# A change to a kernel

A Trainium2 kernel in Tile. Each change is traced through the code before it is run; then its result is given, and at the end why.

## The inputs

From the reference program:

~~~python
D_MODEL = 1024
BATCH = 1
SEQ = 1024
DEPTH = 2
N_MEM = 256
D_MAIN = D_MODEL
N_POOL_GROUPS = 4
POOL_WINDOWS = (2, 4, 8, 16)
POOL_GROUP = D_MAIN // N_POOL_GROUPS
FOX_HEADS = 16
FOX_HEAD_DIM = D_MAIN // FOX_HEADS
MEM_HEADS = 4
MEM_HEAD_DIM = 128
D_MEM = MEM_HEADS * MEM_HEAD_DIM
D_MIX = D_MAIN + D_MEM
D_IN = 2 * D_MIX
N_A = DEPTH // 2
N_B = DEPTH - N_A
Q_BLOCK = 128
ALPHA = (2 * DEPTH) ** 0.25
BETA = (8 * DEPTH) ** -0.25
LN_EPS = 1e-5
kernel_name = "yoco_pool_fox_memory_deepnorm"
_drawn_inputs = setup_inputs
def setup_inputs(seed: int = 0) -> dict:
    key = jax.random.key(seed)
    ks = jax.random.split(key, 12)
    x = jax.random.normal(ks[0], (BATCH, SEQ, D_MODEL), jnp.float32)
    mem = jax.random.normal(ks[1], (BATCH, N_MEM, D_MODEL), jnp.float32)
    w_in = jax.random.normal(ks[2], (DEPTH, D_MODEL, D_IN), jnp.float32) * D_MODEL ** -0.5
    w_mem_kv = jax.random.normal(ks[3], (DEPTH, D_MODEL, 2 * D_MEM), jnp.float32) * D_MODEL ** -0.5
    w_out = jax.random.normal(ks[4], (DEPTH, D_MIX, D_MODEL), jnp.float32) * (D_MIX ** -0.5 * BETA)
    ln_g = 1.0 + 0.02 * jax.random.normal(ks[5], (DEPTH, D_MODEL), jnp.float32)
    ln_b = 0.02 * jax.random.normal(ks[6], (DEPTH, D_MODEL), jnp.float32)
    pool_w = jax.random.normal(ks[7], (N_A, N_POOL_GROUPS, POOL_GROUP, POOL_GROUP), jnp.float32) * POOL_GROUP ** -0.5
    pool_scale = 1.0 + 0.1 * jax.random.normal(ks[8], (N_A, D_MAIN), jnp.float32)
    w_kv_shared = jax.random.normal(ks[9], (D_MODEL, 2 * D_MAIN + FOX_HEADS), jnp.float32) * D_MODEL ** -0.5
    b_forget = jax.random.uniform(ks[10], (FOX_HEADS,), jnp.float32, 1.0, 5.0)
    return {"x": x, "mem": mem, "w_in": w_in, "w_mem_kv": w_mem_kv, "w_out": w_out,
            "ln_g": ln_g, "ln_b": ln_b, "pool_w": pool_w, "pool_scale": pool_scale,
            "w_kv_shared": w_kv_shared, "b_forget": b_forget}
def setup_inputs(seed=0):
    import zlib
    import numpy as np
    out = dict(_drawn_inputs(seed))
    spreads = {}
    factors = {'mem': 3.305,
     'w_mem_kv': 3.125,
     'pool_scale': 4.015,
     'b_forget': 22.04,
     'w_kv_shared': 3.273}
    for name, (base, spread) in spreads.items():
        noise = np.random.default_rng([zlib.crc32(name.encode()), seed]).standard_normal(out[name].shape)
        drawn = base * np.exp(spread * noise) if base else spread * noise
        out[name] = __import__('jax').numpy.asarray(drawn.astype(out[name].dtype))
    for name, factor in factors.items():
        out[name] = (out[name] * factor).astype(out[name].dtype)
    return out
~~~

## The kernel

This version passes the check below.

~~~python
from contextlib import ExitStack
from itertools import islice
import concourse.bass as bass
import concourse.tile as tile
from concourse import mybir
from concourse._compat import with_exitstack
from concourse.masks import make_identity
F32 = mybir.dt.float32
F32R = mybir.dt.float32r
BF16 = mybir.dt.bfloat16
F16 = mybir.dt.float16
I32 = mybir.dt.int32
AF = mybir.ActivationFunctionType
ALU = mybir.AluOpType
AX = mybir.AxisListType
P = 128
S = 1024
D = 1024
KT = D // P
ST = S // P
NH = 512
HEADS = 16
MH = 4
NMEM = 256
WINDOWS = (2, 4, 8, 16)
ALPHA = 4.0 ** 0.25
LN_EPS = 1e-5
MSCALE = 128.0 ** -0.5
NEG = -1.0e30
FW = 256 + HEADS
PE = mybir.EngineType.PE
FRAC = (0.4, 0.6)
LAG = 4
APART = 6 * NH
PSCALE = 2.0 ** 15
SHARE = (1,1,1,1,1,1,1,1)
class Fill:
    def __init__(self):
        self.units, self.left, self.due = [], 0, 0
    def add(self, units, cols):
        self.units.append(units)
        self.left += cols
    def pump(self, cols):
        self.due += cols
        while self.due > 0 and self.units:
            n = next(self.units[0], None)
            if n is None:
                self.units.pop(0)
            else:
                self.due -= n
                self.left -= n
        if not self.units:
            self.due = self.left = 0
def run(units):
    for _ in units:
        pass
@with_exitstack
def trunk_kernel(ctx, tc, x, xT, memT, win, wk, wv0, wv, wmk, wmv, wout, poolw, pscale, lng, lnb, bforget, out):
    nc = tc.nc
    const = ctx.enter_context(tc.tile_pool(name="const", bufs=1))
    pool = ctx.enter_context(tc.tile_pool(name="pool", bufs=2))
    small = ctx.enter_context(tc.tile_pool(name="small", bufs=4))
    psum = ctx.enter_context(tc.tile_pool(name="psum", bufs=2, space=bass.MemoryType.PSUM))
    for _ in range(4):
        nc.vector.memset(small.tile([P, 8], F32, tag="edge", name="edge"), 0.0)
    dram = ctx.enter_context(tc.tile_pool(name="dram", bufs=1, space=bass.MemoryType.DRAM))
    count, low = [0], [False]
    since = [0]
    warm = pool.tile([P, NH], BF16, tag="w", name="warm", bufs=6)
    nc.vector.memset(warm, 0.0)
    idle = psum.tile([P, NH], F32, tag="O", name="idle", bufs=1)
    for _ in range(9):
        nc.tensor.matmul(idle, warm[:, :P], warm, start=True, stop=True)
    def nm(tag):
        count[0] += 1
        return f"{tag}{count[0]}"
    def sb(shape, tag, bufs, dt=F32, where=None):
        return (where or pool).tile(shape, dt, tag=tag, name=nm(tag), bufs=bufs)
    def ps(shape, tag, bufs):
        return psum.tile(shape, F32, tag=tag, name=nm(tag), bufs=bufs)
    def G(shape=(P, S), dt=F32):
        return sb(list(shape), "G", 4, dt)
    def T(shape=(P, S), dt=F32R):
        return sb(list(shape), "T", 6, dt)
    def MK(shape, dt=F32R):
        return sb(list(shape), "MK", 4, dt)
    def raw(shape):
        return sb(list(shape), "raw", 3)
    def wt(shape):
        return sb(list(shape), "w", 6, F32R)
    def tiny(n, dt=F32):
        return small.tile([P, n], dt, tag=f"s{n}{dt}", name=nm("s"))
    def w_slots(tags, where):
        def tiles(k):
            tag, bufs = tags[k]
            if tag == "w":
                return [[wt([P, NH]) for _ in range(2)] for _ in range(2)]
            if tag == "MK":
                pair = [MK([P, 2, NH]) for _ in range(2)]
            elif tag == "PG":
                pair = [sb([P, 2, NH], "P", 4, F32R), sb([P, 2, NH], "G", 4, F32R)]
            else:
                pair = [sb([P, 2, NH], tag, bufs, F32R, where) for _ in range(2)]
            return [[t[:, j, :] for j in range(2)] for t in pair]
        return tiles
    def hi_lo(hi, lo, src):
        nc.scalar.copy(hi, src)
        nc.vector.tensor_tensor(lo, src, hi.bitcast(F32), ALU.subtract)
    def split_w(src_dram, shape):
        r = raw(shape)
        nc.sync.dma_start(r, src_dram)
        h, l = wt(shape), wt(shape)
        if low[0]:
            nc.gpsimd.tensor_scalar(h, r, 1.0, 1.0, ALU.mult, ALU.mult)
        else:
            nc.scalar.copy(h, r)
        (nc.gpsimd if low[0] else nc.vector).tensor_tensor(l, r, h.bitcast(F32), ALU.subtract)
        return h, l
    ident = const.tile([P, P], F32, name="ident")
    make_identity(nc, ident)
    invc = const.tile([P, 16], F32, name="invc")
    for t in range(16):
        nc.vector.memset(invc[:, t : t + 1], 1.0 / (t + 1))
    psc = const.tile([P, 8], F32, name="psc")
    pschalf = const.tile([P, 8], F32, name="pschalf")
    edge = const.tile([P, 40], F32, name="edge")
    nc.vector.memset(edge, 0.0)
    def mm3(acc, terms):
        for i, (a, b) in enumerate(terms):
            nc.tensor.matmul(acc, a, b, start=i == 0, stop=i == len(terms) - 1)
    def slab(pieces_dram, XH, XL, evac, banks=("pj", 3)):
        accs = [ps([P, NH], *banks) for _ in range(2)]
        for pc in range(2):
            ready = isinstance(pieces_dram, list)
            h, l = pieces_dram[pc] if ready else split_w(pieces_dram[pc], [P, 4, P])
            for n in range(2):
                for k in range(4):
                    kt = pc * 4 + k
                    for i, (a, b) in enumerate(((h, XH), (h, XL), (l, XH))):
                        nc.tensor.matmul(
                            accs[n], a[:, k, :], b[:, kt, n * NH : (n + 1) * NH],
                            start=kt == 0 and i == 0, stop=kt == KT - 1 and i == 2,
                        )
                        if kt == KT - 1 and i == 2:
                            evac(slice(n * NH, (n + 1) * NH), accs[n])
                        since[0] += NH
                        yield NH
    SLAB = 48 * NH
    def gate(acc, dst):
        nc.scalar.activation(dst, acc, AF.Tanh, scale=0.5)
        nc.vector.scalar_tensor_tensor(dst, dst, 1.0, acc, ALU.add, ALU.mult)
    def mem_kv(l):
        mh = [T([P, 4, NMEM]) for _ in range(2)]
        ml = [T([P, 4, NMEM]) for _ in range(2)]
        for q in range(4):
            r = raw([P, 2, NMEM])
            nc.sync.dma_start(r, memT[:, 2 * q : 2 * q + 2, :])
            hi_lo(mh[q // 2][:, 2 * (q % 2) : 2 * (q % 2) + 2, :], ml[q // 2][:, 2 * (q % 2) : 2 * (q % 2) + 2, :], r)
        kh, kl = MK([P, MH, NMEM]), MK([P, MH, NMEM])
        vh, vl = MK([P, 2, NH]), MK([P, 2, NH])
        for h in range(MH):
            acc = ps([P, NH], "pj", 3)
            for pc in range(2):
                a, b = split_w(wmk[l, h, pc], [P, 4, P])
                for k in range(4):
                    for i, (w, m) in enumerate(((a, mh), (a, ml), (b, mh))):
                        nc.tensor.matmul(
                            acc[:, :NMEM], w[:, k, :], m[pc][:, k, :],
                            start=pc == 0 and k == 0 and i == 0, stop=pc == 1 and k == 3 and i == 2,
                        )
            hi_lo(kh[:, h, :], kl[:, h, :], acc[:, :NMEM])
        accs = [ps([P, NH], "pj", 3) for _ in range(2)]
        for kt in range(KT):
            a, b = split_w(wmv[l, kt], [P, NH])
            for i, (m, w) in enumerate(((mh, a), (ml, a), (mh, b))):
                for mt in range(2):
                    nc.tensor.matmul(
                        accs[mt], m[kt // 4][:, kt % 4, mt * P : (mt + 1) * P], w,
                        start=kt == 0 and i == 0, stop=kt == KT - 1 and i == 2,
                    )
        for mt in range(2):
            hi_lo(vh[:, mt, :], vl[:, mt, :], accs[mt])
        return kh, kl, vh, vl
    def transposes(src, n, dst_h, dst_l, view=lambda t: t):
        for g in range((n + 3) // 4):
            m = min(4, n - 4 * g)
            t = ps([P, 4, P], "T", 2)
            for j in range(m):
                nc.tensor.transpose(t[:, j, :], src[:, (4 * g + j) * P : (4 * g + j + 1) * P], ident)
            hi_lo(dst_h(g, m), dst_l(g, m), view(t[:, :m, :]))
        since[0] = 0
    def gate_units(w_dram, dst, XH, XL):
        return slab(w_dram, XH, XL, lambda cols, acc: gate(acc, dst[:, cols]))
    def mem_attention(l, XH, XL, kv, qtile, ytile, yd):
        kh, kl, vh, vl = kv
        qs = []
        for h in range(MH):
            qh, ql = qtile(), qtile()
            run(slab(win[l, 8 + h], XH, XL, lambda cols, acc: hi_lo(qh[:, cols], ql[:, cols], acc)))
            qs.append((qh, ql))
        ys, gs = [ytile() for _ in range(MH)], [G() for _ in range(MH)]
        pt, fill = {}, Fill()
        for h in range(MH):
            fill.add(gate_units(win[l, 20 + h], gs[h], XH, XL), SLAB)
        def probs(i):
            p = sb([P, MH, NMEM], "P", 4)
            m, ms, sm, r = tiny(MH), tiny(MH), tiny(MH), tiny(MH)
            for hp in range(2):
                lg = ps([P, 2, NMEM], "L", 2)
                for j in range(2):
                    h = 2 * hp + j
                    qh, ql = (t[:, i * P : (i + 1) * P] for t in qs[h])
                    mm3(lg[:, j, :], ((qh, kh[:, h, :]), (qh, kl[:, h, :]), (ql, kh[:, h, :])))
                two = slice(2 * hp, 2 * hp + 2)
                nc.vector.tensor_reduce(m[:, two], lg, AX.X, ALU.max, negate=True)
                nc.vector.tensor_scalar(ms[:, two], m[:, two], MSCALE, None, ALU.mult)
                for j in range(2):
                    h = 2 * hp + j
                    nc.scalar.activation(
                        p[:, h, :], lg[:, j, :], AF.Exp, bias=ms[:, h : h + 1], scale=MSCALE, accum_out=sm[:, h : h + 1],
                    )
            nc.vector.reciprocal(r, sm)
            for h in range(MH):
                nc.vector.tensor_scalar(p[:, h, :], p[:, h, :], r[:, h : h + 1], 0.5, ALU.mult, ALU.mult)
            return p
        def turn(i, p):
            if i % 2 == 0:
                pt[i // 2] = [[T([P, 4, 2 * P]) for _ in range(2)] for _ in range(2)]
            th, tl = pt[i // 2]
            o = slice((i % 2) * P, (i % 2) * P + P)
            transposes(
                p.rearrange("p h m -> p (h m)"), 2 * MH, lambda g, m: th[g][:, :m, o], lambda g, m: tl[g][:, :m, o],
            )
        def values(c, h):
            acc = ps([P, 2 * P], "O", 1)
            terms = []
            for mt in range(2):
                a, b = vh[:, mt, h * P : (h + 1) * P], vl[:, mt, h * P : (h + 1) * P]
                th, tl = (t[h // 2][:, 2 * (h % 2) + mt, :] for t in pt[c])
                terms += [(a, th), (a, tl), (b, th)]
            mm3(acc, terms)
            nc.vector.tensor_copy(ys[h][:, c * 2 * P : (c + 1) * 2 * P], acc)
        last = None
        with tc.manual_schedule(engines={PE}):
            for t in range(ST + 2):
                part = fill.left / (5 * max(1, ST - t))
                if t < ST:
                    p = probs(t)
                fill.pump(part)
                for h in range(MH):
                    if t >= 3 and t % 2 == 1:
                        values((t - 3) // 2, h)
                    fill.pump(part if h < 3 else 0)
                if last is not None:
                    turn(t - 1, last)
                fill.pump(part)
                last = p if t < ST else None
                if t == ST - 1:
                    fill.pump(float("inf"))
        for h in range(MH):
            nc.vector.tensor_tensor(ys[h], ys[h], gs[h], ALU.mult)
            nc.sync.dma_start(yd[:, h, :], ys[h])
    def out_proj(l, wtile, yd, resid, XH, XL, dst):
        gb = []
        for v in (lng, lnb):
            t = sb([P, D], "P", 4)
            nc.sync.dma_start(t, v[l].partition_broadcast(P))
            gb.append(t)
        ws = [{}, {}]
        for kk in (4, 5, 0, 1, 2, 3):
            for nh in range(2):
                h, lo = wtile(len(ws[0]) + len(ws[1]))
                for j in range(2):
                    r = raw([P, NH])
                    nc.sync.dma_start(r, wout[l, nh, 2 * kk + j])
                    hi_lo(h[j], lo[j], r)
                ws[nh][kk] = (h, lo)
        for sp in range(ST // 2):
            accs = [[ps([P, NH], *bank) for _ in range(2)] for bank in (("pj", 3), ("L", 2))]
            for c in (2, 0, 1):
                src, yh, yl = T([P, 4, 2 * P], F32), T([P, 4, 2 * P]), T([P, 4, 2 * P])
                nc.sync.dma_start(src, yd[c, :, :, sp * 2 * P : (sp + 1) * 2 * P])
                hi_lo(yh, yl, src)
                for a in range(2):
                    for nh in range(2):
                        for k in range(4):
                            kt = 4 * c + k
                            wh, wl = (w[kt % 2] for w in ws[nh][kt // 2])
                            for i, (y, w) in enumerate(((yh, wh), (yh, wl), (yl, wh))):
                                nc.tensor.matmul(
                                    accs[a][nh], y[:, k, a * P : (a + 1) * P], w,
                                    start=kt == 8 and i == 0, stop=kt == 7 and i == 2,
                                )
            for a in range(2):
                s = 2 * sp + a
                rows = slice(s * P, (s + 1) * P)
                z = G()
                nc.sync.dma_start(z, resid[rows, :])
                stats = tiny(12)
                for nh in range(2):
                    zn = z[:, nh * NH : (nh + 1) * NH]
                    nc.vector.scalar_tensor_tensor(zn, zn, ALPHA, accs[a][nh], ALU.mult, ALU.add)
                    nc.vector.bn_stats(stats[:, 6 * nh : 6 * nh + 6], zn)
                mv, v, sd, r, t = tiny(2), tiny(1), tiny(1), tiny(1), tiny(1)
                nc.vector.bn_aggr(mv, stats.rearrange("p (a b) -> p a b", a=2))
                nc.vector.tensor_scalar(v, mv[:, 1:2], LN_EPS, None, ALU.add)
                nc.scalar.activation(sd, v, AF.Sqrt)
                nc.vector.reciprocal(r, sd)
                nc.vector.tensor_scalar(t, r, r, v, ALU.mult, ALU.mult)
                nc.vector.tensor_scalar(t, t, -0.5, 1.5, ALU.mult, ALU.add)
                nc.vector.tensor_tensor(r, r, t, ALU.mult)
                for cols in (slice(0, NH), slice(NH, D)) if s == ST - 1 else (slice(0, D),):
                    nc.vector.scalar_tensor_tensor(z[:, cols], z[:, cols], mv[:, 0:1], gb[0][:, cols], ALU.subtract, ALU.mult)
                for cols in (slice(0, NH), slice(NH, D)) if s == ST - 1 else (slice(0, D),):
                    nc.vector.scalar_tensor_tensor(z[:, cols], z[:, cols], r, gb[1][:, cols], ALU.mult, ALU.add)
                    nc.sync.dma_start(dst[rows, cols], z[:, cols])
                if XH is not None:
                    transposes(
                        z, KT,
                        lambda g, m: XH[:, 4 * g : 4 * g + m, rows], lambda g, m: XL[:, 4 * g : 4 * g + m, rows],
                    )
    XH, XL = (sb([P, KT, S], "A", 2, F32R) for _ in range(2))
    def load_x(kt, parts=1):
        r = T(dt=F32)
        for i in range(parts):
            cols = slice(i * S // parts, (i + 1) * S // parts)
            nc.sync.dma_start(r[:, cols], xT[kt, :, cols])
            hi_lo(XH[:, kt, cols], XL[:, kt, cols], r[:, cols])
    first = [[split_w(win[0, 0, 0], [P, 4, P])], []]
    load_x(0, 2)
    first[1].append(split_w(win[0, 1, 0], [P, 4, P]))
    for kt in range(1, 4):
        load_x(kt)
    for f in range(2):
        first[f].append(split_w(win[0, f, 1], [P, 4, P]))
    for kt in range(4, KT):
        load_x(kt)
    nc.sync.dma_start(psc, pscale)
    nc.vector.tensor_scalar(pschalf, psc, 0.5, None, ALU.mult)
    x1 = dram.tile([S, D], F32, name="x1")
    y0d = dram.tile([3, P, 4, S], F32, name="y0d")
    y1d = dram.tile([3, P, 4, S], F32, name="y1d")
    with tc.tile_pool(name="in0", bufs=1) as in0:
        def bt():
            return sb([P, S], "B", 8, F32R, in0)
        def pool_group(g):
            w = WINDOWS[g]
            pms = []
            for f in (2 * g, 2 * g + 1):
                u = sb([P, S], "P", 4)
                run(slab(
                    first[f] if g == 0 else win[0, f], XH, XL, lambda cols, acc: nc.scalar.copy(u[:, cols], acc),
                    ("L", 2) if f == 1 else ("pj", 3),
                ))
                cur, sh = u, 1
                while sh < w:
                    nxt = G()
                    nc.vector.tensor_tensor(nxt[:, sh:], cur[:, sh:], cur[:, : S - sh], ALU.add)
                    nc.vector.tensor_copy(nxt[:, :sh], cur[:, :sh])
                    cur, sh = nxt, 2 * sh
                pm = G()
                nc.vector.scalar_tensor_tensor(pm[:, w - 1 :], cur[:, w - 1 :], 1.0 / w, u[:, w - 1 :], ALU.mult, ALU.subtract)
                nc.vector.tensor_tensor(pm[:, : w - 1], cur[:, : w - 1], invc[:, : w - 1], ALU.mult)
                nc.vector.tensor_tensor(pm[:, : w - 1], pm[:, : w - 1], u[:, : w - 1], ALU.subtract)
                ph, pl = T(), T()
                hi_lo(ph, pl, pm)
                pms.append((ph, pl))
            r = raw([P, 2, 2 * P])
            nc.sync.dma_start(r, poolw[g])
            wh, wl = (MK([P, 2, 2 * P]) for _ in range(2))
            hi_lo(wh, wl, r)
            ys = []
            for f in (2 * g, 2 * g + 1):
                y = sb([P, S], "Y", 4, F32, in0)
                run(gate_units(win[0, 12 + f], y, XH, XL))
                ys.append(y)
            for d in range(2):
                f = 2 * g + d
                for n in range(2):
                    acc = ps([P, NH], "pj", 3)
                    terms = []
                    for ct in range(2):
                        a, b = wh[:, ct, d * P : (d + 1) * P], wl[:, ct, d * P : (d + 1) * P]
                        ph, pl = (t[:, n * NH : (n + 1) * NH] for t in pms[ct])
                        terms += [(a, ph), (a, pl), (b, ph)]
                    mm3(acc, terms)
                    yn = ys[d][:, n * NH : (n + 1) * NH]
                    nc.vector.scalar_tensor_tensor(yn, acc, pschalf[:, f : f + 1], yn, ALU.mult, ALU.mult)
                nc.sync.dma_start(y0d[f // 4, :, f % 4, :], ys[d])
        pool_group(0)
        kv = mem_kv(0)
        mem_attention(0, XH, XL, kv, bt, lambda: sb([P, S], "Y", 4, F32, in0), y0d[2])
        for g in range(1, 4):
            pool_group(g)
        XH1, XL1 = (sb([P, KT, S], "A", 2, F32R) for _ in range(2))
        wtags = [("MK", 4)] * 2 + [("W", 4)] * 2 + [("B", 8)] * 4 + [("Y", 4)] * 2 + [("PG", 0), ("w", 0)]
        out_proj(0, w_slots(wtags, in0), y0d, x, XH1, XL1, x1)
    XH, XL = XH1, XL1
    with tc.tile_pool(name="in1", bufs=1) as in1:
        def xy():
            return sb([P, S], "B", 10, F32R, in1)
        def vt(shape, dt=F32R):
            return sb(shape, "V", 4, dt, in1)
        kv = mem_kv(1)
        mem_attention(1, XH, XL, kv, xy, lambda: vt([P, S], F32), y1d[2])
        cumn = const.tile([P, ST * HEADS], F32, name="cumn")
        cumd = dram.tile([HEADS, S], F32, name="cumd")
        fg = G((P, 8, ST * HEADS))
        flog = fg[:, 0, :]
        def values_of(u):
            m, e, sc, un = (tiny(1) for _ in range(4))
            nc.vector.tensor_reduce(m, u, AX.X, ALU.max, apply_absolute_value=True)
            nc.vector.tensor_scalar(m, m, 2.0 ** -100, None, ALU.max)
            nc.vector.tensor_scalar(e.bitcast(I32), m.bitcast(I32), 0x7F800000, None, ALU.bitwise_and)
            nc.vector.reciprocal(sc, e)
            nc.vector.tensor_scalar(sc, sc, 2.0 ** 14, None, ALU.mult)
            un = unscale[:, len(done) : len(done) + 1]
            done.append(0)
            nc.vector.tensor_scalar(un, e, 2.0 ** -15 / PSCALE, None, ALU.mult)
            two = MK([P, ST, 2, P], F16)
            by_tile = u.rearrange("p (s t) -> p s t", s=ST)
            nc.scalar.activation(two[:, :, 0, :], by_tile, AF.Copy, scale=sc)
            nc.vector.scalar_tensor_tensor(two[:, :, 1, :], by_tile, sc, two[:, :, 0, :], ALU.mult, ALU.subtract)
            v = vt([P, 2, 2 * ST, 64], F16)
            for b in range(2):
                nc.sync.dma_start_transpose(v[:, b, :, :], two[64 * b : 64 * b + 64].rearrange("p s e t -> p (s e t)"))
            return v, un
        unscale, done = const.tile([P, 8], F32, name="unscale"), []
        toks, first_vs = [], []
        def v_turned():
            for pr in range(2):
                u = MK([P, S], F32)
                for g in range(2):
                    t = ps([P, 4, P], "T", 2)
                    for j in range(4):
                        nc.tensor.transpose(t[:, j, :], toks[g][:, j, pr * P : (pr + 1) * P], ident)
                    nc.scalar.copy(u[:, g * NH : (g + 1) * NH], t.rearrange("p s q -> p (s q)"))
                    yield
                first_vs.append(values_of(u))
        def v_first():
            wh, wl = [MK([P, 4, FW]) for _ in range(2)], [MK([P, 4, FW]) for _ in range(2)]
            toks.extend(T([P, 4, 2 * P], F32) for _ in range(2))
            for kt in range(KT):
                r = raw([P, FW])
                nc.sync.dma_start(r, wv0[kt // 2, :, kt % 2, :])
                hi_lo(wh[kt // 4][:, kt % 4, :], wl[kt // 4][:, kt % 4, :], r)
            for s in range(ST):
                acc = ps([P, NH], "pj", 3)
                for kt in range(KT):
                    a, b = XH[:, kt, s * P : (s + 1) * P], XL[:, kt, s * P : (s + 1) * P]
                    h, l = wh[kt // 4][:, kt % 4, :], wl[kt // 4][:, kt % 4, :]
                    for i, (u, w) in enumerate(((a, h), (a, l), (b, h))):
                        nc.tensor.matmul(acc[:, :FW], u, w, start=kt == 0 and i == 0, stop=kt == KT - 1 and i == 2)
                        yield FW
                nc.scalar.copy(toks[s // 4][:, s % 4, :], acc[:, : 2 * P])
                nc.vector.tensor_tensor(flog[:, s * HEADS : (s + 1) * HEADS], acc[:, 2 * P : FW], bfb, ALU.add)
        def forget_gates():
            n = ST * HEADS
            a, e, z, q, acc, lf, cum = (fg[:, j, :] for j in range(1, 8))
            lp = a
            nc.vector.tensor_scalar(a, flog, -1.0, None, ALU.mult)
            nc.vector.tensor_tensor(a, a, flog, ALU.max)
            nc.scalar.activation(e, a, AF.Exp, scale=-1.0)
            nc.vector.tensor_scalar(z, e, 2.0, None, ALU.add)
            nc.vector.reciprocal(z, z)
            nc.vector.tensor_tensor(z, z, e, ALU.mult)
            nc.vector.tensor_tensor(q, z, z, ALU.mult)
            nc.vector.tensor_scalar(acc, q, 1.0 / 17, 1.0 / 15, ALU.mult, ALU.add)
            for k in (13, 11, 9, 7, 5, 3, 1):
                nc.vector.tensor_tensor(acc, acc, q, ALU.mult)
                nc.vector.tensor_scalar(acc, acc, 1.0 / k, None, ALU.add)
            nc.vector.scalar_tensor_tensor(lp, acc, 2.0, z, ALU.mult, ALU.mult)
            nc.vector.tensor_scalar(lf, flog, 0.0, None, ALU.min)
            nc.vector.tensor_tensor(lf, lf, lp, ALU.subtract)
            tr = G((P, 2, P))
            tri, ones = tr[:, 0, :], tr[:, 1, :]
            nc.gpsimd.memset(ones, 1.0)
            nc.gpsimd.affine_select(tri, ones, [[1, P]], ALU.is_ge, 0.0, base=0, channel_multiplier=-1)
            yield
            ca = ps([P, 2 * P], "O", 1)
            nc.tensor.matmul(ca[:, :n], tri, lf, start=True, stop=False)
            for d in range(1, ST):
                nc.tensor.matmul(ca[:, d * HEADS : n], ones, lf[:, : n - d * HEADS], start=False, stop=d == ST - 1)
            nc.vector.tensor_copy(cum, ca[:, :n])
            nc.vector.tensor_scalar(cumn, cum, -1.0, None, ALU.mult)
            yield
            t = ps([P, 4, P], "T", 2)
            nc.tensor.transpose(t[:, 0, :], cum, ident)
            rows = tr[:, 0, :]
            nc.vector.tensor_copy(rows, t[:, 0, :])
            for i in range(ST):
                nc.sync.dma_start(cumd[:, i * P : (i + 1) * P], rows[i * HEADS : (i + 1) * HEADS, :])
            yield
        pairs = {}
        def qk_units(p):
            halves = (slice(0, 64), slice(64, P)), (slice(64, P), slice(0, 64))
            ks, ws = ([xy() for _ in range(2)] for _ in range(2))
            def k_evac(cols, acc):
                for t, w, (own, other) in zip(ks, ws, halves):
                    nc.scalar.copy(t[own, cols], acc[own, :])
                    nc.vector.tensor_tensor(t[other, cols], acc[own, :], t[own, cols].bitcast(F32), ALU.subtract)
                    for to, of in ((own, other), (other, own)):
                        nc.sync.dma_start(w[to, cols].bitcast(F32), t[of, cols].bitcast(F32))
            yield from slab(wk[p], XH, XL, k_evac)
            qs = [xy() for _ in range(2)]
            def q_evac(cols, acc):
                for t, (own, other) in zip(qs, halves):
                    nc.scalar.activation(t[own, cols], acc[own, :], AF.Copy, scale=-0.125)
                    nc.vector.scalar_tensor_tensor(
                        t[other, cols], acc[own, :], -0.125, t[own, cols].bitcast(F32), ALU.mult, ALU.subtract,
                    )
            yield from slab(win[1, p], XH, XL, q_evac)
            pairs[p] = list(zip(qs, ks, ws))
        def pair_units(p):
            if p >= 2:
                u = MK([P, S], F32)
                yield from slab(wv[p - 2], XH, XL, lambda cols, acc: nc.scalar.copy(u[:, cols], acc))
                vs = values_of(u)
            yield from qk_units(p)
            pairs[p].append(first_vs[p] if p < 2 else vs)
        def start_units(own, following):
            yield from islice(own, 48)
            yield from v_first()
            gates = forget_gates()
            next(gates)
            for _ in v_turned():
                yield from islice(own, 6)
            yield from own
            next(gates)
            yield from islice(following, 9)
            next(gates)
            yield from islice(following, 39)
        def forget_rows(hd):
            R = sb([P, S], "R", 2, F32, in1)
            nc.sync.dma_start(R, cumd[hd].partition_broadcast(P))
            return R
        def probs(hd, i, R, sums, behind):
            q, kx, ky = pairs[hd // 2][hd % 2]
            L = (i + 1) * P
            qs = slice(i * P, L)
            p = sb([P, S], "P", 4)
            nc.gpsimd.tensor_scalar(p[:, :L], R[:, :L], 1.0, cumn[:, i * HEADS + hd : i * HEADS + hd + 1], ALU.mult, ALU.add)
            nc.gpsimd.affine_select(p[:, qs], p[:, qs], [[-1, P]], ALU.is_ge, -NEG, base=0, channel_multiplier=1)
            m = tiny(2)
            top = -NEG
            parts = [(0, L)] if L <= NH else [(0, 384), (384, L)] if L == 640 else [(0, NH), (NH, L)]
            for n, (lo, up) in enumerate(parts):
                lg = ps([P, NH], "L", 2)[:, : up - lo]
                mm3(lg, ((q[:, qs], kx[:, lo:up]), (q[:, qs], ky[:, lo:up])))
                nc.vector.tensor_tensor_reduce(p[:, lo:up], lg, p[:, lo:up], 1.0, top, ALU.add, ALU.min, m[:, n : n + 1])
                top = m[:, n : n + 1]
            behind()
            es = []
            for n, (lo, up) in enumerate(parts):
                e = ps([P, NH], "T", 2)[:, : up - lo]
                nc.scalar.activation(
                    e, p[:, lo:up], AF.Exp, bias=top, scale=-1.0, accum_out=sums[:, n, hd % 2, i : i + 1],
                )
                es.append((lo, up, e))
            return hd, i, es, sums
        def halves(hd, i, es, sums):
            L, r = (i + 1) * P, tiny(1)
            one, two = (sums[:, n, hd % 2, i : i + 1] for n in range(2))
            if len(es) == 2:
                nc.vector.tensor_scalar(r, one, two, 1.0 / PSCALE, ALU.add, ALU.mult)
            else:
                nc.vector.tensor_scalar(r, one, 1.0 / PSCALE, None, ALU.mult)
            nc.vector.reciprocal(r, r)
            pair = sb([P, 2 * S], "P", 4, F16)
            for lo, up, e in es:
                nc.scalar.activation(pair[:, lo:up], e, AF.Copy, scale=r)
                nc.vector.scalar_tensor_tensor(pair[:, L + lo : L + up], e, r, pair[:, lo:up], ALU.mult, ALU.subtract)
            return hd, i, pair
        pt = {}
        def turn(hd, i, two):
            n = 2 * i + 2
            pt[hd, i] = T([P, 2 * ST, P], F16)
            nc.sync.dma_start_transpose(pt[hd, i][:, :n, :], two[:, : n * P])
        def values(hd, c, o):
            (v, _), b = pairs[hd // 2][2], hd % 2
            acc = ps([P, 2 * P], "O", 1)
            for i in (2 * c, 2 * c + 1):
                mm3(
                    acc[:, (i % 2) * P : (i % 2) * P + P],
                    [
                        (v[:, b, 2 * j : 2 * j + 2, :].rearrange("p e d -> p (e d)"), pt[hd, i][:, e * (i + 1) + j, :])
                        for j in range(i + 1) for e in range(2)
                    ],
                )
            own, other = slice(64 * b, 64 * b + 64), slice(64 - 64 * b, P - 64 * b)
            oc = o[own, c * 2 * P : (c + 1) * 2 * P]
            nc.scalar.copy(oc, acc[other, :])
            nc.vector.tensor_tensor(oc, acc[own, :], oc, ALU.add)
        bfb = const.tile([P, HEADS], F32, name="bfb")
        nc.sync.dma_start(bfb, bforget.partition_broadcast(P))
        def pair_out(pr, o, g):
            if g is not None:
                nc.vector.scalar_tensor_tensor(o, o, pairs[pr][2][1], g, ALU.mult, ALU.mult)
            else:
                nc.vector.tensor_scalar(o, o, pairs[pr][2][1], None, ALU.mult)
            nc.sync.dma_start(y1d[pr // 4, :, pr % 4, :], o)
        def late_gate(pr):
            o, g = sb([P, S], "R", 2, F32, in1), G()
            nc.sync.dma_start(o, y1d[pr // 4, :, pr % 4, :])
            yield from gate_units(win[1, 12 + pr], g, XH, XL)
            nc.gpsimd.tensor_tensor(o, o, g, ALU.mult)
            nc.sync.dma_start(y1d[pr // 4, :, pr % 4, :], o)
        def fox(following):
            fill, past, fresh = Fill(), [None] * LAG, [None]
            gs = {}
            def gate_ahead(pr):
                gs[pr] = G()
                fill.add(gate_units(win[1, 12 + pr], gs[pr], XH, XL), SLAB)
            for hd in range(HEADS + 1):
                pr, b = divmod(hd, 2)
                if hd < HEADS:
                    if b == 0:
                        o, sums = G(), sb([P, 4 * ST], "sums", 2, F32, small).rearrange("p (n b i) -> p n b i", n=2, b=2)
                        if 0 < pr < 7:
                            fill.add(pair_units(pr + 1), 3 * SLAB)
                        for ahead in {0: (0, 1), 2: (2,), 4: (4,), 7: (7,)}.get(pr, ()):
                            gate_ahead(ahead)
                        if pr == 0:
                            fill.add(following, SLAB)
                        for late in (3, 5, 6) if pr == 7 else ():
                            fill.add(late_gate(late), SLAB)
                    R = forget_rows(hd)
                for i in range(ST if hd < HEADS else LAG):
                    ahead = sum(SHARE[i:]) + (sum(SHARE) if b == 0 else 0) + (sum(SHARE[:LAG]) if pr == 7 else 0)
                    part = fill.left * SHARE[i] / (ahead if hd < HEADS else sum(SHARE[i:LAG]))
                    new, split = None, []
                    def behind():
                        if fresh[0]:
                            split.append(halves(*fresh[0]))
                            fresh[0] = None
                    if hd < HEADS:
                        new = (hd, i, o)
                        fresh[0] = probs(hd, i, R, sums, behind)
                    else:
                        behind()
                    fill.pump(part * FRAC[0])
                    for what in split:
                        turn(*what)
                    older = past[0]
                    if older and older[1] % 2:
                        values(older[0], older[1] // 2, older[2])
                        if older[0] % 2 and older[1] == ST - 1:
                            pair_out(older[0] // 2, older[2], gs.get(older[0] // 2))
                    fill.pump(part * (1 - FRAC[0]))
                    past = past[1:] + [new]
                if b and pr < 7 or hd == HEADS:
                    fill.pump(float("inf"))
        with tc.manual_schedule(engines={PE}):
            own, following = pair_units(0), pair_units(1)
            run(start_units(own, following))
            low[0] = True
            fox(following)
            low[0] = False
        wtags = [("MK", 4)] * 2 + [("V", 4)] + [("B", 10)] * 5 + [("R", 2), ("V", 4), ("PG", 0), ("w", 0)]
        out_proj(1, w_slots(wtags, in1), y1d, x1, None, None, out)
_INS = [
    "x", "xT", "memT", "win", "wk", "wv0", "wv", "wmk", "wmv", "wout", "poolw", "pscale", "lng", "lnb", "bforget",
]
_OUT = (S, D)
def _layout(x, mem, w_in, w_mem_kv, w_out, ln_g, ln_b, pool_w, pool_scale, w_kv_shared, b_forget):
    import numpy as np
    c = np.ascontiguousarray
    def slabs(w):
        n = w.shape[1] // P
        return c(w.reshape(2, 4, P, n, P).transpose(3, 0, 2, 1, 4))
    x2 = np.asarray(x)[0]
    w_in, w_mem_kv, w_out = np.asarray(w_in), np.asarray(w_mem_kv), np.asarray(w_out)
    wkv = np.asarray(w_kv_shared)
    vcols = wkv[:, D : 2 * D]
    first = np.concatenate([vcols[:, :256], wkv[:, 2 * D :]], axis=1)
    first = c(first.reshape(4, 2, P, FW).transpose(0, 2, 1, 3))
    return {
        "x": c(x2),
        "xT": c(x2.T.reshape(KT, P, S)),
        "memT": c(np.asarray(mem)[0].T.reshape(KT, P, NMEM).transpose(1, 0, 2)),
        "win": np.stack([slabs(w_in[l]) for l in range(2)]),
        "wk": slabs(wkv[:, :D]),
        "wv0": first,
        "wv": slabs(vcols)[2:],
        "wmk": np.stack([slabs(w_mem_kv[l][:, :512]) for l in range(2)]),
        "wmv": np.stack([c(w_mem_kv[l][:, 512:].reshape(KT, P, NH)) for l in range(2)]),
        "wout": np.stack([c(w_out[l].reshape(12, P, 2, NH).transpose(2, 0, 1, 3)) for l in range(2)]),
        "poolw": c(np.asarray(pool_w)[0].reshape(4, 2, P, 256).transpose(0, 2, 1, 3)),
        "pscale": c(np.asarray(pool_scale)[0].reshape(8, P).T),
        "lng": c(np.asarray(ln_g)),
        "lnb": c(np.asarray(ln_b)),
        "bforget": c(np.asarray(b_forget)),
    }
def kernel(**inputs):
    import numpy as _np
    import concourse.bacc as _bacc
    import concourse.tile as _tile
    from concourse import mybir as _mybir
    from concourse.bass_utils import run_bass_kernel_spmd as _run
    nc = _bacc.Bacc("TRN2", target_bir_lowering=False, num_devices=1, dynamic_dma_scratch_size=1024)
    laid = _layout(**inputs)
    arrays, args = {}, []
    for name in _INS:
        a = laid[name]
        arrays[f"in_{name}_dram"] = a
        args.append(nc.dram_tensor(f"in_{name}_dram", a.shape, _mybir.dt.from_np(a.dtype), kind="ExternalInput").ap())
    args.append(nc.dram_tensor("out_0_dram", _OUT, F32, kind="ExternalOutput").ap())
    with _tile.TileContext(nc) as tc:
        trunk_kernel(tc, *args)
    r = _run(nc, [arrays], core_ids=[0])
    return _np.asarray(r.results[0]["out_0_dram"]).reshape(1, S, D)
~~~

## The check

Each version is built for the chip and then run in the instruction-level simulator with its race detector on. The run must end, and the outputs must be finite and agree with the reference within bounds. A version can fail by a data race, a semaphore race, a deadlock, NaN or inf, wrong values, a read of memory that it has not written, or a refusal by the build. The simulator fills memory that was never written with NaN and refuses most reads of bytes that still belong to an earlier tile. Tile gives a tile its slot at its first write; tiles of one tag take their slots in the order in which the code first writes them, while other ready work may be reordered; a deadlock over slots is found when the kernel is built. The race detector takes semaphore waits and drains, with what follows from them, as order. Queue order serves between TensorE's matmuls and transposes, except in the row-tile case below; on another engine it does not order a compute instruction's write after an earlier compute instruction's read, whatever the distance. It also counts as data races, when nothing orders them, two engines on one PSUM bank and 32-partition quadrant, reads included; two matmuls from different row tiles of one tiling mode into one bank and quadrant; and two Pool instructions in which different Q7 cores both read or both write the same 16 partitions, the cores being counted from each operand's start partition. A wait on an engine's compute instruction covers its earlier compute instructions. Most reads of SBUF or PSUM bytes last written under another tensor's name are refused, padding included.

## Change 1, to the kernel above

~~~diff
--- before.py
+++ after.py
@@ -403,7 +403,6 @@
             return sb(shape, "V", 4, dt, in1)
         kv = mem_kv(1)
         mem_attention(1, XH, XL, kv, xy, lambda: vt([P, S], F32), y1d[2])
-        cumn = const.tile([P, ST * HEADS], F32, name="cumn")
         cumd = dram.tile([HEADS, S], F32, name="cumd")
         fg = G((P, 8, ST * HEADS))
         flog = fg[:, 0, :]
@@ -482,7 +481,6 @@
             for d in range(1, ST):
                 nc.tensor.matmul(ca[:, d * HEADS : n], ones, lf[:, : n - d * HEADS], start=False, stop=d == ST - 1)
             nc.vector.tensor_copy(cum, ca[:, :n])
-            nc.vector.tensor_scalar(cumn, cum, -1.0, None, ALU.mult)
             yield
             t = ps([P, 4, P], "T", 2)
             nc.tensor.transpose(t[:, 0, :], cum, ident)
@@ -539,15 +537,14 @@
             L = (i + 1) * P
             qs = slice(i * P, L)
             p = sb([P, S], "P", 4)
-            nc.gpsimd.tensor_scalar(p[:, :L], R[:, :L], 1.0, cumn[:, i * HEADS + hd : i * HEADS + hd + 1], ALU.mult, ALU.add)
-            nc.gpsimd.affine_select(p[:, qs], p[:, qs], [[-1, P]], ALU.is_ge, -NEG, base=0, channel_multiplier=1)
+            nc.gpsimd.affine_select(R[:, qs], R[:, qs], [[-1, P]], ALU.is_ge, -NEG, base=0, channel_multiplier=1)
             m = tiny(2)
             top = -NEG
             parts = [(0, L)] if L <= NH else [(0, 384), (384, L)] if L == 640 else [(0, NH), (NH, L)]
             for n, (lo, up) in enumerate(parts):
                 lg = ps([P, NH], "L", 2)[:, : up - lo]
                 mm3(lg, ((q[:, qs], kx[:, lo:up]), (q[:, qs], ky[:, lo:up])))
-                nc.vector.tensor_tensor_reduce(p[:, lo:up], lg, p[:, lo:up], 1.0, top, ALU.add, ALU.min, m[:, n : n + 1])
+                nc.vector.tensor_tensor_reduce(p[:, lo:up], lg, R[:, lo:up], 1.0, top, ALU.add, ALU.min, m[:, n : n + 1])
                 top = m[:, n : n + 1]
             behind()
             es = []
@@ -577,7 +574,7 @@
             pt[hd, i] = T([P, 2 * ST, P], F16)
             nc.sync.dma_start_transpose(pt[hd, i][:, :n, :], two[:, : n * P])
         def values(hd, c, o):
-            (v, _), b = pairs[hd // 2][2], hd % 2
+            (v, un), b = pairs[hd // 2][2], hd % 2
             acc = ps([P, 2 * P], "O", 1)
             for i in (2 * c, 2 * c + 1):
                 mm3(
@@ -589,16 +586,16 @@
                 )
             own, other = slice(64 * b, 64 * b + 64), slice(64 - 64 * b, P - 64 * b)
             oc = o[own, c * 2 * P : (c + 1) * 2 * P]
-            nc.scalar.copy(oc, acc[other, :])
-            nc.vector.tensor_tensor(oc, acc[own, :], oc, ALU.add)
+            nc.scalar.activation(oc, acc[other, :], AF.Copy, scale=un[own])
+            nc.vector.scalar_tensor_tensor(oc, acc[own, :], un[own], oc, ALU.mult, ALU.add)
         bfb = const.tile([P, HEADS], F32, name="bfb")
         nc.sync.dma_start(bfb, bforget.partition_broadcast(P))
-        def pair_out(pr, o, g):
-            if g is not None:
-                nc.vector.scalar_tensor_tensor(o, o, pairs[pr][2][1], g, ALU.mult, ALU.mult)
-            else:
-                nc.vector.tensor_scalar(o, o, pairs[pr][2][1], None, ALU.mult)
-            nc.sync.dma_start(y1d[pr // 4, :, pr % 4, :], o)
+        def pair_out(pr, c, o, g):
+            for k in {1: (3, 2, 1), 0: (0,)}.get(c, ()) if g is not None else ():
+                cols = slice(k * 2 * P, (k + 1) * 2 * P)
+                nc.gpsimd.tensor_tensor(o[:, cols], o[:, cols], g[:, cols], ALU.mult)
+            if c == 0:
+                nc.sync.dma_start(y1d[pr // 4, :, pr % 4, :], o)
         def late_gate(pr):
             o, g = sb([P, S], "R", 2, F32, in1), G()
             nc.sync.dma_start(o, y1d[pr // 4, :, pr % 4, :])
@@ -626,6 +623,7 @@
                             fill.add(late_gate(late), SLAB)
                     R = forget_rows(hd)
                 for i in range(ST if hd < HEADS else LAG):
+                    tile_of = ST - 1 - i
                     ahead = sum(SHARE[i:]) + (sum(SHARE) if b == 0 else 0) + (sum(SHARE[:LAG]) if pr == 7 else 0)
                     part = fill.left * SHARE[i] / (ahead if hd < HEADS else sum(SHARE[i:LAG]))
                     new, split = None, []
@@ -634,18 +632,18 @@
                             split.append(halves(*fresh[0]))
                             fresh[0] = None
                     if hd < HEADS:
-                        new = (hd, i, o)
-                        fresh[0] = probs(hd, i, R, sums, behind)
+                        new = (hd, tile_of, o)
+                        fresh[0] = probs(hd, tile_of, R, sums, behind)
                     else:
                         behind()
                     fill.pump(part * FRAC[0])
                     for what in split:
                         turn(*what)
                     older = past[0]
-                    if older and older[1] % 2:
+                    if older and older[1] % 2 == 0:
                         values(older[0], older[1] // 2, older[2])
-                        if older[0] % 2 and older[1] == ST - 1:
-                            pair_out(older[0] // 2, older[2], gs.get(older[0] // 2))
+                        if older[0] % 2:
+                            pair_out(older[0] // 2, older[1] // 2, older[2], gs.get(older[0] // 2))
                     fill.pump(part * (1 - FRAC[0]))
                     past = past[1:] + [new]
                 if b and pr < 7 or hd == HEADS:
~~~

### Trace

1. Hunks in order.
 - `cumn` (const tile, 512 B per partition) and its write go.
 - `probs` masks `R[:, qs]` in place (tag R, Pool) in place of building `p`; `tensor_tensor_reduce` reads `R[:, lo:up]` and becomes the first writer of `p` (tag P).
 - `values` multiplies by `un[own]` (a column of `unscale`) in both evacuation instructions of bank tag O.
 - `pair_out` takes `c`, multiplies column blocks by `g` on Pool and stores at `c == 0`.
 - `fox` walks tiles as `tile_of = ST - 1 - i` and triggers `values` on even tiles.

2. `cumn`. The removed term is `-cum` of the query. It sat on the partition, so it was constant along a row of logits. `top` is the row minimum over all parts, and the exponent is `exp(top - p)`, so a row constant cancels. Could the larger offsets lose precision? `b_forget` is drawn from 1 to 5 and multiplied by 22.04, giving 22 to 110. `flog` therefore stays well above zero at the projection's scale, the log gates are tiny, and `R` is small next to the logits. No other printed line reads `cumn`. `cum` still feeds the transpose into `cumd`.

3. In-place mask. Does a mask left by one tile poison another? First trip: tile 7, `L = 1024`, masks columns 896..1023 and reads 0..1023. Second: tile 6, `L = 896`, masks 768..895 and reads only 0..895. Middle: tile 3 masks 384..511 and reads 0..511. Last: tile 0 masks and reads 0..127. Each later tile reads only columns below every earlier mask, plus its own. With ascending order this would fail; descending closes it. `forget_rows(hd)` allocates and reloads `R` for every head, so nothing carries over.

4. Ordering on `R`. Tile 7's reduce (Vector) reads columns 512..1023, and then Pool writes 768..895 for tile 6. That is a write after a read across engines, on tracked tiles. Both go through Tile accesses of `R`, outside any critical section, so a wait is generated; the DMA fill is covered likewise. The cost is time only.

5. `p`. Who writes it before the exponent reads it? For `L = 1024` the parts are (0,512) and (512,1024); for 640, (0,384) and (384,640); for 128, (0,128). Each part is written by the reduce before `AF.Exp` reads `p[:, lo:up]`, and columns past `L` are never read. The reduce has one PSUM input, `lg`, and one SBUF input, `R`, which the Trainium skill's PSUM page allows (at most one tensor input from PSUM).

6. P slots. Four slots, in first-write order p(j), pair(j-1), p(j+1), pair(j). p(j+1) takes the slot of p(j-1), whose last readers are the exponents of trip j-1. pair(j) takes that of pair(j-2), released by the transposing DMA of trip j-1. Moving the first write of `p` from Pool to Vector makes Vector wait only on older trips. T banks: tile 7 takes two at once; `behind()` evacuates the previous tile's before the new `e` tiles are written. No cycle.

7. `values` trigger. Positions in a head are 0..7 with tiles 7..0. Entry position 1 is tile 6, even, so `values(c=3)` needs `pt` of tiles 6 and 7. It runs four trips later, at trip 5, when tiles down to position 4 have been turned. Position 7 is tile 0, c=0, handled at trip 3 of the next head. The trips match the old odd-tile ones, so `pt` (six T slots) stays at five live tiles: turn k needs the slot of k-6, released by trip k-1 at the latest, while the turn is at k+1. Likewise B, V and G tiles are released at the same trips as before.

8. `un[own]`. Is the scale on the right partition? `values_of` scales `u` by channel: head b's channel d is partition 64b+d. In `acc`, rows 0..63 are the e=0 half and 64..127 the e=1 half, both indexed by d, and they are summed into `o[own]`. So the factor for output row 64b+d is `un[64b+d]`, which is `un[own]`; both halves take it. `un` is a power of two: `e` keeps only exponent bits and the multiplier is 2^-30, so scaling before the add changes no rounding in the normal range. `unscale`'s column is written in `values_of`, before the pair is registered.

9. Operand rules. Activation reads `acc[other]` from PSUM with a scale pointer at `own`. For b=0 that is input partition 64, scale partition 0, output partition 0. Does the differing start matter? A pointer scalar is its own `[P, 1]` operand with its own start. The compiler restriction in the Trainium skill's VectorE page compares SBUF inputs of listed Vector instructions; it is not about this activation. The Vector instruction has `un[own]` and `oc` both starting at 64b, hence the same quadrant, and `acc` in PSUM. Legal on the printed evidence.

10. `pair_out`. Does `g` exist when Pool multiplies? For odd heads c=3 and c=2 give no blocks. c=1 comes at trip 1 of the next head and multiplies blocks 3, 2, 1; c=0 at trip 3 multiplies block 0, then stores. Each odd head with `pr < 7` ends in `pump(inf)`, so gates 0, 1, 2 and 4 are already traced. For pair 7, gate 7 heads a queue of four slabs; by the end of head 15 a share of 16/20 is pumped, 3.2 slabs, so gate 7 is done. No block is rewritten after its multiply: c=0 touches only columns 0..255.

11. Pairs 3, 5 and 6. `g` is None, so they store unscaled by a gate but already scaled by `un`; `late_gate` reloads and multiplies. Pair 6 stores at head 14, trip 3, when at most 0.8 slab is pumped; `late_gate(6)` starts after three slabs. The load is traced after the store.

12. Pool neighbours. `affine_select`, the weight splits and the new products all start at partition 0 over 128 partitions, so each Q7 core keeps its own 16 rows. None of them touches PSUM.

13. Weighing: no certain fault was found. The riskiest new access is the in-place mask of `R`, closed by `tile_of = ST - 1 - i` and the per-head reload; second is the scale pointer starting at another partition than its input. The forecast is that the version passes.

Verdict before the run: it passes the check (chance of passing: 87 in 100).

### Result

The version passed the check. It also gave the right result on a Trainium2 chip.

## Why change 1 passed

A near version read memory that it had not written, or went out of bounds:

~~~text
RuntimeError: Attempt to read data for sbuf tensor G1325_7389 (id: 977) accessed memory that's potentially conflicting with
  - G983_5889 (line 78, id: 758)
~~~

From that version to this one:

~~~diff
--- before.py
+++ after.py
@@ -592,6 +592,6 @@
         nc.sync.dma_start(bfb, bforget.partition_broadcast(P))
         def pair_out(pr, c, o, g):
-            cols = slice(c * 2 * P, (c + 1) * 2 * P)
-            if g is not None:
+            for k in {1: (3, 2, 1), 0: (0,)}.get(c, ()) if g is not None else ():
+                cols = slice(k * 2 * P, (k + 1) * 2 * P)
                 nc.gpsimd.tensor_tensor(o[:, cols], o[:, cols], g[:, cols], ALU.mult)
             if c == 0:
~~~

The place most easily broken is the read of the gate `g` in `pair_out`. Descending tiles run `values` for c=3 at trip 5 of the pair's odd head and c=2 at trip 7. The gate of pair 2 stands in `fill` behind `pair_units(3)`: three slabs, then one, spread over 16 trips. At trip 5 of head 5, 13.4 trip shares (3.35 slabs) have been pumped, about 17 of the gate's 48 units, while its halves are written only at units 36 and 48. At trip 7 it is 3.85 slabs, about 41 units, so columns 512..1023 are still unwritten.

The near version multiplied block `c` at once, so blocks 3 and 2 read columns of a G tile with no write behind them. As the check states, Tile gives a slot at the first write, so the bytes belonged to another tile. The message names two G tiles; that the read one is the gate of pair 2 is likely, not printed.

This version keeps it right with `{1: (3, 2, 1), 0: (0,)}.get(c, ())`. c=1 falls in trip 1 of the next head, after `if b and pr < 7 or hd == HEADS: fill.pump(float("inf"))`. Pair 7 gets no such pump after head 15, but its gate heads the queue and 3.2 slabs are pumped by then.

The trace in hindsight. Step 10 decided it: it asked whether `g` exists when Pool multiplies, and closed that with the deferral to c=1, the `pump(inf)` and the 16/20 share of four slabs, which recounts to 3.2. It did not work out that a multiply at c=3 would have come too early for pair 2, and step 13 ranked other accesses as riskier than this one. Steps 7, 10 and 11 recount correctly: trip 5, then 1 and 3 of the next head, and 0.68 slab at the store of pair 6, within "at most 0.8 slab". The result, with the chip run, settles step 9's doubt about a scale pointer that starts at another partition than its input.

To carry over. When a change reverses the tile order or consumes a result in earlier pieces, recount by trip how far the background filler has issued each producer. Here the columns of a gate tile may be read only after their own writes in code order.
